# A change to a kernel

A Trainium2 kernel in Tile. Each change is traced through the code before it is run; then its result is given, and at the end why.

## The inputs

From the reference program:

~~~python
D_MODEL = 1024
BATCH = 1
SEQ = 512
DEPTH = 1
EPS = 1e-6
GLA_HEADS = 4
GLA_HDK = 48
GLA_HDV = 96
GLA_DK = GLA_HEADS * GLA_HDK
GLA_DV = GLA_HEADS * GLA_HDV
GLA_LR = 16
GLA_TAU = 16.0
GLA_CHUNK = 64
SB_HEADS = 6
SB_HD = 64
SB_W = SB_HEADS * SB_HD
SB_BLOCK = 128
POOL_WINDOWS = (2, 4, 8, 16)
POOL_GROUPS = 4
POOL_GC = 64
POOL_W = POOL_GROUPS * POOL_GC
POOL_MAX = 16
D_MIX = GLA_DV + SB_W + POOL_W
PROJ_SIZES = (GLA_DK, GLA_DK, GLA_DV, GLA_DV, GLA_LR, SB_W, SB_W, SB_W, POOL_W)
D_PROJ = GLA_DK * 2 + GLA_DV * 2 + GLA_LR + SB_W * 3 + POOL_W
MOE_GROUPS = 4
MOE_EPG = 8
N_EXPERTS = MOE_GROUPS * MOE_EPG
MOE_TOPK = 2
D_EXPERT = 256
PLE_DIM = 256
kernel_name = "hybrid_gla_stickbreak_pool_hmoe"
_drawn_inputs = setup_inputs
def setup_inputs(seed: int = 0) -> dict:
    key = jax.random.key(seed)
    ks = jax.random.split(key, 24)
    L, D = DEPTH, D_MODEL
    nrm = lambda k, shape, s: jax.random.normal(k, shape, jnp.float32) * s
    gain = lambda k, shape: 1.0 + 0.02 * jax.random.normal(k, shape, jnp.float32)
    return {
        "x": nrm(ks[0], (BATCH, SEQ, D), 1.0),
        "p": nrm(ks[1], (DEPTH, BATCH, SEQ, PLE_DIM), 1.0),
        "norm1_g": gain(ks[2], (L, D)),
        "w_in": nrm(ks[3], (L, D, D_PROJ), D ** -0.5),
        "gla_w_lr2": nrm(ks[4], (L, GLA_LR, GLA_DK), GLA_LR ** -0.5),
        "gla_b_lr": nrm(ks[5], (L, GLA_DK), 0.1),
        "gla_norm_g": gain(ks[6], (L, GLA_HDV)),
        "pool_w": nrm(ks[7], (L, POOL_GROUPS, POOL_GC, POOL_GC), POOL_GC ** -0.5),
        "pool_scale": gain(ks[8], (L, POOL_W)),
        "w_out": nrm(ks[9], (L, D_MIX, D), D_MIX ** -0.5),
        "norm2_g": gain(ks[10], (L, D)),
        "router_group_w": nrm(ks[11], (L, D, MOE_GROUPS), D ** -0.5),
        "router_group_b": nrm(ks[12], (L, MOE_GROUPS), 0.01),
        "router_exp_w": nrm(ks[13], (L, D, N_EXPERTS), D ** -0.5),
        "router_exp_b": nrm(ks[14], (L, N_EXPERTS), 0.01),
        "exp_w_gate": nrm(ks[15], (L, N_EXPERTS, D, D_EXPERT), D ** -0.5),
        "exp_w_up": nrm(ks[16], (L, N_EXPERTS, D, D_EXPERT), D ** -0.5),
        "exp_w_down": nrm(ks[17], (L, N_EXPERTS, D_EXPERT, D), D_EXPERT ** -0.5),
        "ple_norm_g": gain(ks[18], (L, D)),
        "ple_gate_w": nrm(ks[19], (L, D, D), D ** -0.5),
        "ple_gate_b": nrm(ks[20], (L, D), 0.01),
        "ple_proj_w": nrm(ks[21], (L, PLE_DIM, D), PLE_DIM ** -0.5),
        "final_norm_g": gain(ks[22], (D,)),
    }
def setup_inputs(seed=0):
    import zlib
    import numpy as np
    out = dict(_drawn_inputs(seed))
    spreads = {}
    factors = {'gla_norm_g': 14.157,
     'pool_scale': 11.63,
     'router_group_b': 8.0,
     'router_exp_b': 18.707,
     'ple_norm_g': 64.0,
     'ple_gate_b': 64.0,
     'final_norm_g': 8.01,
     'norm2_g': 4.388}
    for name, (base, spread) in spreads.items():
        noise = np.random.default_rng([zlib.crc32(name.encode()), seed]).standard_normal(out[name].shape)
        drawn = base * np.exp(spread * noise) if base else spread * noise
        out[name] = __import__('jax').numpy.asarray(drawn.astype(out[name].dtype))
    for name, factor in factors.items():
        out[name] = (out[name] * factor).astype(out[name].dtype)
    return out
~~~

## The kernel

This version passes the check below. Parts that the changes do not touch are left out, as marked.

~~~python
from contextlib import ExitStack, nullcontext
import concourse.bass as bass
import concourse.tile as tile
from concourse import mybir
from concourse._compat import with_exitstack
F32 = mybir.dt.float32
F32R = mybir.dt.float32r
BF = mybir.dt.bfloat16
I32 = mybir.dt.int32
U32 = mybir.dt.uint32
U8 = mybir.dt.uint8
AF = mybir.ActivationFunctionType
ALU = mybir.AluOpType
PSUM = bass.MemoryType.PSUM
P = 128
S = 512
D = 1024
NT = S // P
KC = D // P
EPS = 1e-6
NWP = 5
WO_EARLY = (4, 5, 6, 7)
WO_LATE = (3, 0, 1, 2)
W_IN = (384, 400, 384, 384, 256, 384, 384)
FILL = (8, 3, 0, 1, 0, 1, 0, 1, 0, 1, 1, 1, 4, 2, 2, 2, 9)
WORK = {4: (0, 3, 1), 5: (0, 3, 1), 6: (0, 3, 1), 7: (0, 3, 1), 8: (0, 1, 1),
        9: (1, 3, 1), 10: (1, 3, 1), 11: (1, 3, 1), 12: (0, 2, 1), 13: (1, 4, 1), 14: (1, 4, 1), 15: (1, 4, 1)}
AHEAD = 3
NR, NL = 4, 9
CLEAR = (7, 8, 9, 10)
CAP = 64
def bcast(ap, parts=P):
    return bass.AP(tensor=ap.tensor, offset=ap.offset, ap=[[0, parts]] + [list(a) for a in ap.ap])
class Banks:
    USES = {"pj": (0, 1, 2), "z": (3, 4, 5, 6), "po": (7,),
            "pe": (0, 1, 2), "gu": (0, 1), "dn": (2, 3), "sc": (4, 5), "s4": (4, 5, 2, 3), "pg": (0, 1, 2, 3),
            "xt": (6,), "ht": (7,), "dp": (2, 3), "z3": (4, 5, 6)}
    def __init__(self, pool):
        self.pool, self.n = pool, {}
    def __call__(self, name, use):
        i = self.n[use] = self.n.get(use, -1) + 1
        banks = self.USES[use]
        return self.pool.tile([P, 512], F32, name=name, tag=f"b{banks[i % len(banks)]}")
def rsqrt_cols(nc, pool, ms, n, tag, K):
    r = pool.tile([P, n], F32, name=tag, tag=tag, bufs=2)
    nc.gpsimd.tensor_tensor(r, ms, K["mhalf"][:, :n], ALU.pow)
    return r
def split(nc, h, l, src):
    nc.scalar.activation(h, src, AF.Copy)
    nc.vector.tensor_tensor(l, src, h.bitcast(F32), ALU.subtract)
def out_proj(nc, K, mixh, mixl, hf, t, ks):
# ... lines 52 to 54 left out
    for i, k in enumerate(ks):
        for a, b in ((mixh, 0), (mixh, 1), (mixl, 0)):
            nc.tensor.matmul(p, a[k][:, ts_], K["wo"][k][:, b, hs], start=(n == 0), stop=(n == 3 * len(ks) - 1))
            n += 1
        if i < len(ks) - 1:
            yield
    y = K["h1"][t][:, hs]
    nc.vector.tensor_tensor(y, y, p, ALU.add)
    yield
def mixers(ctx, tc, A, K, dbg):
    nc = tc.nc
    V, SC, PE, G = nc.vector, nc.scalar, nc.tensor, nc.gpsimd
    ident, mix, ps = K["ident"], K["mix"], K["ps"]
    sv = mix.tile([P, NT, 512], F32, name="sv", tag="m0")[:, :, :384]
    chunk = {}
    for i, js in ((3, (2, 3)), (1, (4, 5)), (2, (6, 7))):
        m = mix.tile([P, len(js), 2, S], F32R, name="mx", tag=f"m{i}")
# ... lines 72 to 76 left out
    pp = pctx.enter_context(tc.tile_pool(name="proj", bufs=1, side="left"))
    gectx = ExitStack()
    ge = gectx.enter_context(tc.tile_pool(name="ge", bufs=1, side="right"))
    gqT = ge.tile([P, 2, S], F32, name="gqT")
    gkT = ge.tile([P, 2, S], F32, name="gkT")
    gv = ge.tile([P, NT, 384], F32, name="gv")
    gs = ge.tile([P, NT, 384], F32, name="gs")
    sp = ge.tile([P, NT, 256], F32, name="sp")
    ntri = ge.tile([P, P], F32R, name="ntri")
    nones = ge.tile([P, P], F32R, name="nones")
    cum = ge.tile([P, P], F32R, name="cum")
    mask = ge.tile([P, 64], F32, name="mask")
    wlr2 = ge.tile([P, 256], F32, name="wlr2")
    wpool = ge.tile([P, 2, P], F32, name="wpool")
    pcol = ge.tile([P, 5], F32, name="pcol")
    pcorr = ge.tile([P, 2, 16], F32, name="pcorr")
    gng = ge.tile([P, 384], F32, name="gng")
    sbctx = ExitStack()
    sb = sbctx.enter_context(tc.tile_pool(name="sb", bufs=1, side="right"))
    half = lambda name: sb.tile([P, 16 + S], F32, name=name, tag="half", bufs=4)
    sqk = {}
    skl = K["eu"].tile([P, 3, S], F32R, name="skl", tag="u7")
    en = [0]
    def e_tile():
        n, en[0] = en[0] % 6, en[0] + 1
        return (gs, gv)[n // 3].rearrange("p t n -> p (t n)")[:, 512 * (n % 3):512 * (n % 3) + 512]
    def pj():
        return ps("pj", "pj")
    def pz():
        return ps("z", "z")
    xh = [pp.tile([P, S], F32R, name=f"xh{i}") for i in range(KC)]
    xl = [pp.tile([P, S], F32R, name=f"xl{i}") for i in range(KC)]
    g1 = pp.tile([P, KC], F32, name="g1")
    nc.scalar.dma_start(g1, A["norm1_g"])
    wp = []
    zeros = K["eu"].tile([P, 2048], F32, name="zero", tag="u6")
    G.memset(zeros[:, 256:], 0.0)
    def load_w(upto):
        with tc.high_priority() if len(wp) > 3 else nullcontext():
            while len(wp) < min(upto, 28):
                j, k0 = len(wp) // 4, 2 * (len(wp) % 4)
                raw = pp.tile([P, 2, 400], F32, name="wraw", tag="wraw", bufs=3)[:, :, :W_IN[j]]
                got = nc.sync.dma_start(raw, A["w_in"][j][:, k0:k0 + 2, :W_IN[j]])
                if len(wp) in CLEAR:
                    n = 256 * CLEAR.index(len(wp))
                    with tc.issue_after(got.ins):
                        nc.sync.dma_start(K["yd"][n:n + 256, :].rearrange("(p a) n -> p (a n)", a=2), zeros)
                w = pp.tile([P, 2, 2, 400], F32R, name="wp", tag="wp", bufs=NWP)[:, :, :, :W_IN[j]]
                split(nc, w[:, 0], w[:, 1], raw)
                wp.append(w)
    def piece(j, k):
        load_w(4 * j + k // 2 + NWP)
        w = wp[4 * j + k // 2]
        return w[:, 0, k % 2], w[:, 1, k % 2]
    xr = []
    for k in range(KC):
        tag, n = ("half", 4) if k < 7 else ("a", 2)
        xr.append(e_tile() if k < 3 else sb.tile([P, S], F32, name="xr", tag=tag, bufs=n))
# ... lines 135 to 144 left out
    with tc.issue_after(ld.ins):
        nc.sync.dma_start(ident, A["ident"])
        tri = sb.tile([P, 1280], F32, name="tri", tag="tl", bufs=2)[:, :256]
# ... lines 148 to 154 left out
    onec = pp.tile([P, 1], F32, name="onec")
    V.memset(onec, 1.0)
    ms = pp.tile([P, NT], F32, name="ms")
    rs = pp.tile([P, NT], F32, name="rs")
    R = pp.tile([P, S], F32, name="R")
    def warm(n):
        V.memset(zeros[:, :256], 0.0)
        z = zeros.bitcast(BF)[:, :512]
        p = pj()
        for _ in range(n):
            PE.matmul(p, z[:, :P], z, start=True, stop=True)
    def rms_cols():
        pm = ps("pm", "po")
        for t in range(NT):
            PE.matmul(pm[:, t:t + 1], xr[0][:, t * P:(t + 1) * P], onec, start=True, stop=True)
        V.tensor_scalar(ms, pm[:, :NT], 1.0 / D, EPS, ALU.mult, ALU.add)
        G.tensor_tensor(rs, ms, K["mhalf"][:, :NT], ALU.pow)
    def rms_row():
        pr = ps("pr", "po")
        for t in range(NT):
            PE.transpose(pr[:, t * P:(t + 1) * P], rs[:, t:t + 1].to_broadcast([P, P]), ident)
        SC.activation(R, pr, AF.Copy)
    def proj_T(j, blocks, at={}):
# ... lines 178 to 186 left out
        def rest():
            for (_, out, scale), q in zip(blocks, p):
                if isinstance(out, list):
                    for i, o in enumerate(out):
                        V.tensor_tensor(o, q[64 * i:64 * i + 64], R[64 * i:64 * i + 64], ALU.mult)
                elif scale is None:
                    V.tensor_tensor(out, q, R, ALU.mult)
                else:
                    V.scalar_tensor_tensor(out, q, scale, R, ALU.mult, ALU.mult)
        return rest
    def proj_tok(j, out, at={}, lr=None):
# ... lines 198 to 211 left out
    def sb_head(h, out):
# ... lines 213 to 215 left out
        th = sb.tile([P, 1280], F32R, name="th", tag="th", bufs=2)
        tl = sb.tile([P, 1280], F32R, name="tl", tag="tl", bufs=2)
        a = out[i0] = sb.tile([P, 1280], F32, name="a", tag="a", bufs=2)
        below = None
        def parts(o, n, t):
            V.tensor_copy(th[:, o:o + n], t[:, :n])
            V.tensor_tensor(tl[:, o:o + n], t[:, :n], th[:, o:o + n].bitcast(F32), ALU.subtract)
# ... lines 223 to 277 left out
    def pool_mix(c, u):
        w = [sb.tile([P, 1280], F32, name="pw", tag=("a", "tl")[c], bufs=2)[:, :16 + S] for _ in range(2)]
        cur = u
        steps = (1, 2) if c == 0 else (1, 2, 4, 8)
        for i, d in enumerate(steps):
            nxt = w[i % 2]
            lo = 64 if i == len(steps) - 1 else 0
            if lo:
                V.tensor_copy(nxt[:64, :], cur[:64, :])
# ... lines 287 to 296 left out
    def log_sigmoid(out, x, tmp):
        SC.activation(tmp, x, AF.Abs)
        SC.activation(tmp, tmp, AF.Exp, scale=-1.0)
        SC.activation(tmp, tmp, AF.Ln, bias=1.0)
        V.scalar_tensor_tensor(out, x, 0.0, tmp, ALU.min, ALU.subtract)
    def gate_decay():
        for t in range(NT):
            p = pz()[:, :256]
            r = slice(32 * t, 32 * t + 32)
            PE.matmul(p, lrT[r], wlr2[r], start=True, stop=True)
            log_sigmoid(sp[:, t], p, e_tile()[:, :256])
    def gate_silu(t):
        tmp, sig = (gl.tile([P, 384], F32, name=n, tag=n, bufs=2) for n in ("tmp", "sig"))
        log_sigmoid(sig, gs[:, t, :], tmp)
        SC.activation(sig, sig, AF.Exp)
        G.tensor_tensor(gs[:, t, :], gs[:, t, :], gng, ALU.mult)
        G.tensor_tensor(gs[:, t, :], gs[:, t, :], sig, ALU.mult)
    def qk(j, *which, at={}):
        src = [half("sq")[:, :S] for _ in which]
        out = proj_T(j, [(i, x, 0.125 if kind == "q" else None) for x, (i, kind, c) in zip(src, which)], at)
        def rest():
            out()
            for x, (i, kind, c) in zip(src, which):
                if c not in sqk:
                    sqk[c] = K["eu"].tile([P, 4, S], F32R, name="sqk", tag=f"u{4 + c}")
# ... lines 322 to 332 left out
        return rest
    with tc.manual_schedule(engines={mybir.EngineType.PE}):
        warm(9)
        rest = qk(0, (0, "q", 0), (1, "k", 0), (2, "q", 1), at={7: rms_cols})
# ... lines 337 to 366 left out
    for k in WO_EARLY:
        w = K["wo"][k] = K["eu"].tile([P, 2, D], F32R, name="wo", tag=f"u{k}")
        for hf in range(2):
            raw = pp.tile([P, 2, 400], F32, name="wraw", tag="wraw", bufs=3).rearrange("p k n -> p (k n)")[:, :512]
# ... lines 371 to 375 left out
    hp = ctx.enter_context(tc.tile_pool(name="hp", bufs=1, side="left"))
    K["hp"] = hp
    hh = [hp.tile([P, 2, D], F32, name=f"h1_{j}", tag=f"h{j}") for j in range(2)]
# ... lines 379 to 382 left out
    def fill(n):
        for _ in range(n):
            next(parts, None)
    gctx = ExitStack()
    gl = gctx.enter_context(tc.tile_pool(name="gl", bufs=1, side="right"))
    E1 = gl.tile([P, 2, S], F32, name="E1")
    spl, sph = (gl.tile([P, NT, 256], F32R, name="sp2", tag=tag) for tag in ("E2", "E3"))
    kot = sp
    spf = sp.rearrange("p t n -> p (t n)")
    att = [gl.tile([P, NT, 64], F32, name=f"att{h}") for h in range(4)]
    ST = mix.tile([P, 2, 7, 96], F32, name="ST", tag="m0")
    o = gv
    oms = gl.tile([P, NT, 4], F32, name="oms")
# ... lines 396 to 398 left out
    for t in range(NT):
        SC.activation(sph[:, t], sp[:, t], AF.Copy)
        V.tensor_tensor(spl[:, t], sp[:, t], sph[:, t].bitcast(F32), ALU.subtract)
    chunks = lambda a: a.rearrange("p (n s) -> p n s", s=64)
    hv = lambda a: a.rearrange("p (h v) -> p h v", h=4)
    pe = ExitStack()
    pe.enter_context(tc.manual_schedule(engines={mybir.EngineType.PE}))
    cums = []
    for c in range(2):
# ... lines 408 to 412 left out
    E2, E3 = (gl.tile([P, 2, S], F32, name=tag, tag=tag) for tag in ("E2", "E3"))
# ... lines 414 to 457 left out
    def heads(t):
# ... lines 459 to 477 left out
        V.tensor_tensor(o[:, t], gs[:, t], o[:, t], ALU.mult)
    def finish(t):
        p = ps("pt", "z")
        for c in range(3):
            PE.transpose(p[:, c * P:(c + 1) * P], o[:, t, c * P:(c + 1) * P], ident)
        pv = p[:, :384].rearrange("p (c n) -> p c n", c=3)
        ts_ = slice(t * P, (t + 1) * P)
        SC.activation(m[:, :, 0, ts_], pv[:, :2], AF.Copy)
        SC.activation(mixh[2][:, ts_], pv[:, 2], AF.Copy)
        V.tensor_tensor(m[:, :, 1, ts_], pv[:, :2], m[:, :, 0, ts_].bitcast(F32), ALU.subtract)
        V.tensor_tensor(mixl[2][:, ts_], pv[:, 2], mixh[2][:, ts_].bitcast(F32), ALU.subtract)
# ... lines 489 to 491 left out
    m = mix.tile([P, 2, 2, S], F32R, name="mx", tag="m0")
    for j in range(2):
        mixh[j], mixl[j] = m[:, j, 0], m[:, j, 1]
    for t in range(NT):
        finish(t)
        fill(FILL[13 + t])
    pe.close()
# ... lines 499 to 505 left out
def body(tc, A, out, dbg=None, stage=9):
    nc = tc.nc
    G = nc.gpsimd
    with ExitStack() as ctx:
        K = {}
        per = ctx.enter_context(tc.tile_pool(name="per", bufs=1, side="left"))
        K["mix"] = ctx.enter_context(tc.tile_pool(name="mix", bufs=1, side="right"))
        K["ident"] = per.tile([P, P], F32, name="ident")
        K["mhalf"] = per.tile([P, 16], F32, name="mhalf")
        G.memset(K["mhalf"], -0.5)
        K["eu"] = ctx.enter_context(tc.tile_pool(name="eu", bufs=1, side="left"))
        K["ps"] = Banks(ctx.enter_context(tc.tile_pool(name="ps", bufs=1, space=PSUM)))
        nc.scalar.preload_act_table_set("natural_log_exp_and_others")
        K["dram"] = ctx.enter_context(tc.tile_pool(name="dram", bufs=1, space=bass.MemoryType.DRAM))
        K["yd"] = K["dram"].tile([2 * S, D], F32, name="yd")
# ... lines 521 to 523 left out
def ffn(ctx, tc, A, K, mixh, mixl, out, dbg, stage):
    nc = tc.nc
    V, SC, PE, G = nc.vector, nc.scalar, nc.tensor, nc.gpsimd
    AX = mybir.AxisListType.X
    ident, mix = K["ident"], K["mix"]
    dram, yd = K["dram"], K["yd"]
    ul = ctx.enter_context(tc.tile_pool(name="ul", bufs=1, side="left"))
    cw = ctx.enter_context(tc.tile_pool(name="cw", bufs=1, side="left"))
    mw = ctx.enter_context(tc.tile_pool(name="mw", bufs=1, side="left"))
    ur = ctx.enter_context(tc.tile_pool(name="ur", bufs=1, side="right"))
    h1 = K["h1"]
    ring = [(ul, f"u{i}") for i in range(3, NL)] + [(K["eu"], f"u{k}") for k in WO_EARLY]
    ring += [(ul, "u2")] + [(ur, f"u{i}") for i in range(NR)]
    raw_slots = ring[NL - 4], (ul, "u2")
    wo_slots = [(ul, "u0"), (ul, "u1"), (mix, "m1"), (mix, "m2")]
    ring += wo_slots[:2]
    slot_of = {}
    def unit(dt, shape, slot=None):
        slot = slot or ring.pop(0)
        u = slot[0].tile(shape, dt, name="unit", tag=slot[1])
        slot_of[id(u)] = slot, u
        return u
    def free(*us):
        ring.extend(slot_of[id(u)][0] for u in us)
    def big(n, dt=F32, shape=(P, D)):
        return mw.tile(list(shape), dt, name="big", tag=f"big{n}")
    def xt_half(hf, dt=F32):
        return mw.tile([P, 4, P], dt, name="xT", tag=f"xT{hf}")
    order = ExitStack()
    order.enter_context(tc.manual_schedule(engines={mybir.EngineType.SP}))
    g2c = cw.tile([P, KC], F32, name="g2c")
    rw = cw.tile([P, KC, 36], F32, name="rw", tag="rw")
    rb = mw.tile([P, 36], F32, name="rb")
    cm = cw.tile([P, 3, P], BF, name="cm")
    io = cw.tile([P, 104], F32, name="io")
    g3c = cw.tile([P, KC], F32, name="g3c")
    stri, ones, identb = cm[:, 0], cm[:, 1], cm[:, 2]
    iota32, iota64 = io[:, 0:32], io[:, 32:96]
    cmf = cw.tile([P, 576], F32, name="cmf", tag="cmf")[:, :384]
    ps = K["ps"]
    wo = K["wo"]
    def load_wo():
        raws = [unit(F32, [P, 2, D], slot) for slot in raw_slots]
        for i, k in enumerate(WO_LATE):
            raw = raws[i // 2][:, i % 2]
            nc.sync.dma_start(raw, A["w_out"][k])
            wo[k] = unit(F32R, [P, 2, D], wo_slots[i])
            SC.activation(wo[k][:, 0], raw, AF.Copy)
            (V if i >= 2 else G).tensor_tensor(wo[k][:, 1], raw, wo[k][:, 0].bitcast(F32), ALU.subtract)
    def part(hf, t, ks):
        for _ in out_proj(nc, K, mixh, mixl, hf, t, ks):
            pass
    slab, loads = {}, []
    def load_units(m=96):
        while ring and m and len(slab) < 96:
            n, m = len(slab), m - 1
            n = n - n % 6 + (0, 3, 1, 4, 2, 5)[n % 6]
            slab[n] = unit(F32, [P, 2048])
            loads.append(nc.sync.dma_start(slab[n], A["w_exp"][n // 3, n % 3]).ins)
            if len(loads) > AHEAD:
                tc.add_manual_dep(loads[-1], loads[-1 - AHEAD].name,
                                  mybir.DependencyInfo(mybir.DependencyClass.Sync, mybir.DependencyReason.DATA))
    load_wo()
    load_units(6)
# ... lines 588 to 597 left out
    hd = dram.tile([S, D], F32, name="hd")
    Ab = mw.tile([P, NT, 40], BF, name="Ab")
    pre = mw.tile([P, NT, 4], F32, name="pre")
    pr_ = cw.tile([P, 576], F32, name="pr", tag="cmf")
# ... lines 602 to 604 left out
    gp = mw.tile([P, NT, 8], F32, name="gp")
    V.memset(gp, -3.0e38)
    def small(name, n, dt=F32, bufs=2):
        return mw.tile([P, n], dt, name=name, tag=name, bufs=bufs)
    def zt(name):
        return ps(name, "z")
    rt_in, rt_r = {}, {}
    def route_in(t, hf):
# ... lines 613 to 621 left out
        junk = mw.tile([P, 512], BF, name="junk", tag="hidT")
# ... lines 623 to 625 left out
    def logits(t, hf):
        ms2, hT, pl = rt_in[t]
        for k in range(4 * hf, 4 * hf + 4):
            PE.matmul(pl[:, :36], hT[hf][:, k % 4], rw[:, k], start=(k == 0), stop=(k == KC - 1))
# ... lines 630 to 669 left out
    def position(t):
        pp = ps("pp", "z3" if t > 1 else "z")
        for j in range(t):
            PE.matmul(pp[:, :36], ones, Ab[:, j, :36], start=(j == 0), stop=False)
        PE.matmul(pp[:, :36], stri, Ab[:, t, :36], start=(t == 0), stop=True)
        V.scalar_tensor_tensor(posA[:, t], Ab[:, t, :32], -1024.0, pp[:, :32], ALU.mult, ALU.add)
        SC.activation(pre[:, t], pp[:, 32:36], AF.Copy)
    def rms_parts(t):
        d = small("rp", 1)
        a = rt_r[t]
        for c in range(10, 13):
            V.tensor_copy(Rt[:, t, :, c:c + 1], a[:, None, :].to_broadcast([P, 16, 1]))
            if c < 12:
                V.tensor_tensor(d, a, Rt[:, t, 0, c:c + 1], ALU.subtract)
                a = d
    def weights(t, g8, e8, id2, c0):
# ... lines 686 to 700 left out
        V.scalar_tensor_tensor(cw, c0, wk[:, 0:1], c1, ALU.mult, ALU.add)
        rt = lambda i: Rt[:, t, :, 2 * i:2 * i + 2]
        pe = lambda a: a.rearrange("p (i e) -> p i e", e=2)
        V.tensor_copy(rt(0), pe(cw))
        V.tensor_tensor(pe(c0), pe(cw), rt(0), ALU.subtract)
# ... lines 706 to 708 left out
    halves = [(t, hf) for t in range(NT) for hf in range(2)]
    def run(steps, n=99):
        for _ in range(n):
            if next(steps, 0) == 0:
                return False
        return True
    with tc.manual_schedule(engines={mybir.EngineType.PE}):
        for hf in range(2):
            part(hf, 0, WO_LATE[:2])
        for n in range(len(halves) - 1):
            part(halves[n][1], halves[n][0], WO_LATE[2:] if n < 2 else WO_LATE)
            if n >= 2:
# ... lines 721 to 723 left out
            if n >= 2:
                t, hf = halves[n - 2]
                if hf:
                    run(route(t))
                    rms_parts(t)
                    load_units(2)
                    if t > 0:
                        position(t - 1)
                        run(weights(t - 1, *chosen[t - 1]))
                elif t > 1:
                    position(t - 1)
                    run(weights(t - 1, *chosen[t - 1]))
        with tc.manual_schedule(engines={mybir.EngineType.DVE}):
            last_part = out_proj(nc, K, mixh, mixl, 1, NT - 1, WO_LATE)
            run(last_part, 2)
            logits(NT - 2, 1)
            steps = [route(t) for t in (NT - 2, NT - 1)]
            run(steps[0], 7)
            run(last_part)
        ring.extend(((mix, "m3"), (mix, "m1"), (mix, "m2")))
        for hf in range(2):
            route_in(NT - 1, hf)
# ... lines 746 to 753 left out
    SL = mw.tile([P, 4, 14], F32, name="SL")
    wsl = mw.tile([P, 16], F32, name="wsl")
    rsl = mw.tile([P, 16], F32, name="rslot")
    idx = mw.tile([P, 16], I32, name="idx")
    idy = mw.tile([P, 16], I32, name="idy")
    xg2 = mix.tile([P, 2, D], F32, name="xg", tag="m0")
# ... lines 760 to 762 left out
    def slot_sums(i, c0, c1):
        p = ps("sl", "ht")
        for t in range(NT):
            PE.matmul(p[:, c0:c1], Dm[i][:, t].rearrange("p e s -> p (e s)"), Rt[:, t, i, c0:c1], start=(t == 0), stop=(t == NT - 1))
        V.tensor_copy(SL[:, i % 4, c0:c1], p[:, c0:c1])
    def one_hot(i, t):
        if t == 0:
            Dm[i] = mw.tile([P, NT, 2, 64], BF, name="Dm", tag="Dm")
        V.tensor_tensor(Dm[i][:, t], iota64[:, None, :].to_broadcast([P, 2, 64]),
                        posA[:, t, 2 * i:2 * i + 2, None].to_broadcast([P, 2, 64]), ALU.is_equal)
    def fetch(i):
        slot_sums(i, 6 if i < 2 else 0, 8 if i < 2 else 14 if i == 15 else 13)
        V.scalar_tensor_tensor(idx[:, i:i + 1], SL[:, i % 4, 6:7], 1024.0, SL[:, i % 4, 7:8], ALU.add, ALU.add)
        G.indirect_dma_start(out=xg[i % 2], out_offset=None, in_=hd,
                             in_offset=bass.IndirectOffsetOnAxis(ap=idx[:, i:i + 1], axis=0),
                             bounds_check=S - 1, oob_is_err=False)
    def slots_of(i):
        for t in range(NT):
            one_hot(i, t)
        fetch(i)
    def slot_weights(i):
        if i < 2:
            slot_sums(i, 0, 13)
        no = small("no", 1)
        V.tensor_tensor(no, SL[:, i % 4, 6:7], SL[:, i % 4, 7:8], ALU.add)
        for e in range(2):
            r = slice(64 * e, 64 * e + 64)
            V.tensor_reduce(wsl[r, i:i + 1], SL[r, i % 4, :6].rearrange("p (c e) -> p e c", e=2)[:, e], AX, ALU.add)
            V.scalar_tensor_tensor(idy[r, i:i + 1], SL[r, i % 4, 8 + e:9 + e], 1024.0, no[r], ALU.add, ALU.add)
        r, w = rsl[:, i:i + 1], wsl[:, i:i + 1]
        V.tensor_reduce(r, SL[:, i % 4, 10:13], AX, ALU.add)
        V.scalar_tensor_tensor(w, r, r, w, ALU.mult, ALU.mult)
    def one_hot_0(t):
        V.tensor_tensor(hot[:, t].rearrange("p (e s) -> p e s", e=2), iota64[:, None, :].to_broadcast([P, 2, 64]),
                        posA[:, t, 0:2, None].to_broadcast([P, 2, 64]), ALU.is_equal)
    x0 = []
    def spread(t):
        if t == 0:
            x0.extend(ps("x0", "dp") for _ in range(2))
        for c in range(KC):
            PE.matmul(x0[c // 4][:, c % 4 * P:(c % 4 + 1) * P], h1[t][:, c * P:(c + 1) * P], hot[:, t],
                      start=(t == 0 and c % 4 == 0), stop=(t == NT - 1), skip_group_check=True)
    def gather_T(i, hf):
        xTs[i, hf] = xt_half(hf)
        if i == 0:
            p = x0[hf]
        else:
            p = ps("xt", "dn" if hf else "xt")
            for k in range(4):
                PE.transpose(p[:, k * P:(k + 1) * P], xg[i % 2][:, (4 * hf + k) * P:(4 * hf + k + 1) * P], ident)
        V.tensor_tensor(xTs[i, hf], p.rearrange("p (a b) -> p a b", a=4),
                        g2c[:, 4 * hf:4 * hf + 4, None].to_broadcast([P, 4, P]), ALU.mult)
    hid_, out_, DTs = {}, {}, {}
    def gate_up(i, between):
        w = [[slab[6 * i + 3 * e + j] for j in range(3)] for e in range(2)]
        gu = ps("gu", "gu")
        for k in range(KC):
# ... lines 820 to 824 left out
        sg, hid = mw.tile([P, 256], F32, name="sg", tag="hidT"), cw.tile([P, 256], F32, name="hid", tag="rw")
# ... lines 826 to 831 left out
    def down(i, behind=lambda n: None):
        w, hid = hid_[i]
        pT = ps("ht", "ht")[:, :256].rearrange("p (f n) -> p f n", f=2)
        hT = mw.tile([P, 2, P], F32, name="hidT", tag="hidT")
# ... lines 836 to 842 left out
        for hf in range(2):
# ... lines 844 to 858 left out
        if i < 15:
            G.indirect_dma_start(out=yd, out_offset=bass.IndirectOffsetOnAxis(ap=idy[:, i:i + 1], axis=0), in_=o, in_offset=None,
                                 bounds_check=2 * S - 1, oob_is_err=False)
    order.enter_context(tc.manual_schedule(engines={mybir.EngineType.PE}))
    load_units(1)
    with tc.manual_schedule(engines={mybir.EngineType.DVE}):
        run(steps[0])
        for t in (0, 1):
            one_hot_0(t)
        logits(NT - 1, 1)
        run(steps[1], 3)
        position(NT - 2)
        spread(0)
        run(steps[1], 2)
        one_hot_0(NT - 2)
        spread(1)
        run(steps[1])
        for t in (NT - 2, NT - 1):
            rms_parts(t)
# ... lines 878 to 883 left out
        for hf in range(2):
            gather_T(0, hf)
        one_hot(1, NT - 1)
    ring.extend(((K["hp"], "h0"), (K["hp"], "h1")))
    load_units()
    def first():
        with tc.manual_schedule(engines={mybir.EngineType.DVE}):
            fetch(1)
            steps = [weights(t, *chosen[t]) for t in (NT - 2, NT - 1)]
            for w in steps:
                run(w, 1)
            for w in steps:
                run(w)
        with tc.issue_after(K["exp"].ins):
            SC.preload_act_table_set("sigmoid_and_others")
    perm_d = dram.tile([S, 1], I32, name="perm")
    perm, perm2 = (mw.tile([P, NT], I32, name=n) for n in ("perm1", "perm2"))
    off = mw.tile([P, 4], F32, name="off")
    def ranks():
        po = ps("of", "sc")
# ... lines 904 to 918 left out
    def rows_of(dst, src, ix, n):
        G.indirect_dma_start(out=dst, out_offset=None, in_=src, in_offset=bass.IndirectOffsetOnAxis(ap=ix, axis=0),
                             bounds_check=n - 1, oob_is_err=False)
    pl, eo = {}, []
    def ple_load():
        pl["p"], pl["w"] = unit(F32, [P, 2, D]), unit(F32, [P, 2, D])
        nc.sync.dma_start(pl["w"], A["ple_proj_w"])
        for t in range(NT):
            rows_of(pl["p"][:, 0, t * 256:t * 256 + 256], A["p"], perm[:, t:t + 1], S)
    def ple_steps(pT, n):
        for j in range(8):
            t, hf = j // 2, j % 2
            p = ps("pe", "sc")
            for c in range(0, 512, n):
                for k in range(2):
                    m = hf * 512 + c
                    PE.matmul(p[:, c:c + n], pT(t, k), pl["w"][:, k, m:m + n], start=(k == 0), stop=(k == 1))
                    if c + n == 512 and k:
                        SC.activation(eo[t // 2][:, t % 2, hf * 512:hf * 512 + 512], p, AF.Copy)
                    yield
    def ple_work():
        a, b = pl["p"][:, 0], pl["p"][:, 1]
        for j in range(2):
            p = ps("xt", "xt")
            for c in range(4):
                PE.transpose(p[:, c * P:(c + 1) * P], a[:, (4 * j + c) * P:(4 * j + c + 1) * P], ident)
            SC.activation(b[:, 512 * j:512 * j + 512], p, AF.Copy)
            yield
        yield from ple_steps(lambda t, k: b[:, (2 * t + k) * P:(2 * t + k + 1) * P], 512)
    gr, rows_ = [], []
    hs_, ys, T = {}, {}, {}
    def gate_load(j):
        gr.append(unit(F32, [P, 2, D]))
        nc.sync.dma_start(gr[j], A["ple_gate_w"][:, 2 * j:2 * j + 2])
    def rows_load():
        rows_.append(unit(F32, [P, 2, D]))
        nc.sync.dma_start(rows_[0][:, 0], bcast(A["ple_gate_b"]))
        nc.sync.dma_start(rows_[0][:, 1], bcast(A["final_norm_g"]))
        K["h3"] = unit(F32, [P, 4, 512])
    def load_h(j):
        u = unit(F32, [P, 2, D])
        for n in range(2):
            hs_[2 * j + n] = u[:, n]
            rows_of(u[:, n], hd, perm[:, 2 * j + n:2 * j + n + 1], S)
    def load_y(t):
        if t not in ys:
            ys[t] = unit(F32, [P, 2, D])
        for r, ix in enumerate((perm, perm2)):
            rows_of(ys[t][:, r], yd, ix[:, t:t + 1], 2 * S)
    def begin(t):
        T[t] = dict(h=hs_[t], x=unit(F32, [P, 2, D], slot_of[id(ys[t])][0]), e=eo[t // 2][:, t % 2], n=t)
    def add_y(t, rs=(0, 1)):
        for r in rs:
            V.tensor_tensor(hs_[t], hs_[t], ys[t][:, r], ALU.add)
    def mean_sq(ms, m):
        if ms is None:
            ms = small("msq", 1)
            V.tensor_scalar(ms, m, 1.0 / D, EPS, ALU.mult, ALU.add)
        else:
            V.scalar_tensor_tensor(ms, m, 1.0 / D, ms, ALU.mult, ALU.add)
        return ms
    def turn(q, hf):
        p = ps("xt", "xt")
        for k in range(4):
            PE.transpose(p[:, k * P:(k + 1) * P], q["h"][:, (4 * hf + k) * P:(4 * hf + k + 1) * P], ident)
        V.tensor_tensor(q["x"][:, 0, hf * 512:hf * 512 + 512].rearrange("p (a b) -> p a b", a=4),
                        p.rearrange("p (a b) -> p a b", a=4),
                        g3c[:, 4 * hf:4 * hf + 4, None].to_broadcast([P, 4, P]), ALU.mult)
    def rms(q):
        m2 = small("pm", 2)
        for hf in range(2):
            hs = slice(hf * 512, hf * 512 + 512)
            SC.activation(q["x"][:, 1, hs], q["h"][:, hs], AF.Square, accum_out=m2[:, hf:hf + 1])
        ms = mean_sq(mean_sq(None, m2[:, 0:1]), m2[:, 1:2])
        q["r"] = rsqrt_cols(nc, mw, ms, 1, "rsp", K)
    def prep(q):
        for hf in range(2):
            turn(q, hf)
        rms(q)
    def finish(q, store, pieces, bank):
        m, ms, ot = small("lm", 4), None, q["x"][:, 1]
        for j, (c0, n) in enumerate(pieces):
            hs = slice(c0, c0 + n)
            p = ps("pg", bank)[:, :n]
            for k in range(KC):
                PE.matmul(p, q["x"][:, 0, k * P:k * P + P], gr[k // 2][:, k % 2, hs], start=(k == 0), stop=(k == KC - 1))
                if k < KC - 1:
                    yield
            g = K["h3"][:, 2 * (q["n"] % 2) + c0 // 512, c0 % 512:c0 % 512 + n]
            V.scalar_tensor_tensor(g, p, q["r"], rows_[0][:, 0, hs], ALU.mult, ALU.add)
            SC.activation(g, g, AF.Sigmoid)
            V.tensor_tensor(g, g, q["e"][:, hs], ALU.mult)
            V.tensor_tensor(g, g, q["h"][:, hs], ALU.add)
            SC.activation(ot[:, hs], g, AF.Square, accum_out=m[:, j:j + 1])
            V.tensor_tensor(ot[:, hs], g, rows_[0][:, 1, hs], ALU.mult)
            ms = mean_sq(ms, m[:, j:j + 1])
            if j < len(pieces) - 1:
                yield
        r = rsqrt_cols(nc, mw, ms, 1, "rsl", K)
        SC.activation(ot[:, :384], ot[:, :384], AF.Copy, scale=r)
        V.tensor_scalar(ot[:, 384:], ot[:, 384:], r, None, ALU.mult)
        store(q, ot)
        yield
    def by_group(q, ot):
        G.indirect_dma_start(out=out, out_offset=bass.IndirectOffsetOnAxis(ap=perm[:, q["n"]:q["n"] + 1], axis=0), in_=ot, in_offset=None,
                             bounds_check=S - 1, oob_is_err=False)
    def tile_work(t):
        add_y(t)
        begin(t)
        for hf in range(2):
            turn(T[t], hf)
            yield
        rms(T[t])
        yield from finish(T[t], by_group, ((0, 512), (512, 512)), "sc")
    def all_work():
        yield from ple_work()
        free(pl["p"], pl["w"])
        for t in range(2):
            yield from tile_work(t)
    work = all_work()
    DT = {}
    def last_slots():
        ra = small("ra", 4)
        V.tensor_scalar(ra, iota32[:, :4], -64.0, SL[:, 15 % 4, 13:14], ALU.mult, ALU.add)
        V.tensor_scalar(ra, ra, -1025.0, None, ALU.add)
        d = xt_half(0, F32R)
        V.tensor_tensor(d.rearrange("p a (b s) -> p (a b) s", b=2)[:, :4], iota64[:, None, :].to_broadcast([P, 4, 64]),
                        ra[:, :, None].to_broadcast([P, 4, 64]), ALU.is_equal)
        DT.update({2: d[:, 0], 3: d[:, 1]})
    def scatter(t, hf):
        sc = ps("sc", "sc")
        for q in range(2):
            PE.matmul(sc, DT[t], out_[15][hf][q], start=(q == 0), stop=(q == 1))
        y = hs_[t][:, 512 * hf:512 * hf + 512]
        V.tensor_tensor(y, y, sc, ALU.add)
    ov = {}
    def beyond():
        cws = mw.tile([P, NT, 32], F32, name="cws", tag="Dm")
        cwe = cws.rearrange("p t (i e) -> p t i e", e=2)
        V.tensor_tensor(cwe, Rt[:, :, :, 0:2], Rt[:, :, :, 2:4], ALU.add)
        V.tensor_tensor(cwe, cwe, Rt[:, :, :, 4:6], ALU.add)
        V.scalar_tensor_tensor(cws, posA, CAP - 1024.0, cws, ALU.is_ge, ALU.mult)
        om, omx = mw.tile([P, 1], BF, name="om"), small("omx", 4)
        V.tensor_reduce(omx[:, 0:1], cws, mybir.AxisListType.XY, ALU.max)
        V.tensor_scalar(omx[:, 1:2], off[:, 2:3], float(P), None, ALU.is_lt)
        V.tensor_scalar(omx[:, 2:3], off[:, 3:4], 2.0 * P, None, ALU.is_lt)
        V.tensor_reduce(omx[:, 3:4], omx[:, :3], AX, ALU.max)
        V.tensor_scalar(om, omx[:, 3:4], 0.0, None, ALU.is_gt)
        ov.update(cws=cws, om=om)
    def count_beyond():
        on = ov["on"] = mw.tile([1, 1], I32, name="on")
        po = ps("pov", "xt")
        PE.matmul(po[:1, :1], ov["om"], ones[:, :1], start=True, stop=True)
        V.tensor_copy(on, po[:1, :1])
    def between(i):
        n = WORK.get(i, (0, 0, 0))[1]
        def go(k):
            if i == 0 and k == 0:
                first()
            if i == 1 and k == 6:
                ranks()
            if k == (0 if i else KC - 1) and i + 2 < 16:
                slots_of(i + 2)
            if k == 4 and i < 2:
                for t in range(NT):
                    one_hot(i, t)
            if k == (2 if i > 1 else 6):
                slot_weights(i)
            if k in (1, 3, 5, 6)[:n]:
                run(work, 1)
            if i in (8, 12) and k == 6:
                load_y(i // 4 - 2)
            if i == 15 and k == 2:
                beyond()
            if i == 15 and k == 5:
                last_slots()
        return go
    ends = ExitStack()
    for i in range(16):
        if i == 14:
            ends.enter_context(tc.manual_schedule(engines={mybir.EngineType.Activation, mybir.EngineType.DVE}))
        ahead, _, behind = WORK.get(i, (0, 0, 0))
        run(work, ahead)
        gate_up(i, between(i))
        free(*(slab[6 * i + n] for n in (0, 3, 1, 4)))
        if i == 15:
            break
        if i == 2:
            ple_load()
        if i == 3:
            eo += [unit(F32, [P, 2, D]) for _ in range(2)]
        if i == 5:
            for j in range(4):
                gate_load(j)
        if i == 7:
            rows_load()
            load_h(0)
        if i in (7, 11):
            ys[i // 4 - 1] = unit(F32, [P, 2, D])
        if i == 13:
            load_h(1)
        load_units()
        gather_T(i + 1, 1)
        run(work, behind)
        down(i, lambda n: gather_T(i + 1, 0))
        free(slab[6 * i + 2], slab[6 * i + 5])
        if i == 14:
            for t in (2, 3):
                load_y(t)
        load_units()
    run(work, WORK[15][2])
    def behind_down(n):
        if n < 2:
            add_y(2, (n,))
            run(work, 1)
    down(15, behind_down)
    for t in (2, 3):
        if t == 3:
            add_y(3)
        begin(t)
        for hf in range(2):
            scatter(t, hf)
        if t == 2:
            prep(T[2])
            count_beyond()
    run(work)
    steps = finish(T[2], by_group, ((0, 512), (512, 512)), "pg")
    run(steps, 10)
    prep(T[3])
    run(steps)
    run(finish(T[3], by_group, ((0, 512), (512, 256), (768, 256)), "pg"))
    free(slab[92], slab[95], *(T[t]["x"] for t in range(NT)))
    ends.close()
    order.close()
    n_over = nc.values_load(ov["on"][0:1, 0:1], min_val=0, max_val=P)
    def overflow(h, slots):
        ocd = dram.tile([32, P, NT], F32, name="ocd")
        for t in range(NT):
            nc.sync.dma_start(ocd.rearrange("e p t -> p e t")[:, :, t], ov["cws"][:, t])
        with tc.For_i(0, 32, 1) as e:
            w = [unit(F32, [P, 2048], slots[j]) for j in range(3)]
            for j in range(3):
                nc.sync.dma_start(w[j], A["w_exp"][bass.ds(e, 1), j].rearrange("o p n -> (o p) n"))
            oc = mw.tile([P, NT], F32, name="oc")
            nc.sync.dma_start(oc, ocd[bass.ds(e, 1)].rearrange("o p n -> (o p) n"))
            for t in range(NT):
                xr = unit(F32, [P, 2, D], slots[7])[:, 0]
                nc.sync.dma_start(xr, hd[t * P:(t + 1) * P, :])
                xT = [xt_half(hf) for hf in range(2)]
                for hf in range(2):
                    p = ps("xt", "xt")
                    for k in range(4):
                        PE.transpose(p[:, k * P:(k + 1) * P], xr[:, (4 * hf + k) * P:(4 * hf + k + 1) * P], ident)
                    V.tensor_tensor(xT[hf], p.rearrange("p (a b) -> p a b", a=4),
                                    g2c[:, 4 * hf:4 * hf + 4, None].to_broadcast([P, 4, P]), ALU.mult)
                gu = ps("gu", "gu")
                for k in range(KC):
                    PE.matmul(gu, xT[k // 4][:, k % 4], w[k // 4][:, 512 * (k % 4):512 * (k % 4) + 512], start=(k == 0), stop=(k == KC - 1))
                sg, hid = mw.tile([P, 256], F32, name="sg", tag="hidT"), cw.tile([P, 256], F32, name="hid", tag="rw")
                SC.activation(sg, gu[:, :256], AF.Sigmoid, scale=rt_r[t])
                SC.activation(hid, gu[:, :256], AF.Copy, scale=oc[:, t:t + 1])
                V.tensor_tensor(hid, hid, gu[:, 256:], ALU.mult)
                V.tensor_tensor(hid, hid, sg, ALU.mult)
                V.tensor_scalar(hid, hid, rt_r[t], rt_r[t], ALU.mult, ALU.mult)
                pT = ps("ht", "ht")[:, :256].rearrange("p (f n) -> p f n", f=2)
                hT = mw.tile([P, 2, P], F32, name="hidT", tag="hidT")
                for f in range(2):
                    PE.transpose(pT[:, f], hid[:, f * P:(f + 1) * P], ident)
                SC.activation(hT, pT, AF.Copy)
                for hf in range(2):
                    dn = ps("dn", "dn")
                    for f in range(2):
                        PE.matmul(dn, hT[:, f], w[2][:, 1024 * f + 512 * hf:1024 * f + 512 * hf + 512],
                                  start=(f == 0), stop=(f == 1))
                    y = h[t][:, 512 * hf:512 * hf + 512]
                    V.tensor_tensor(y, y, dn, ALU.add)
    def other_path():
        slots = ring[:9]
        assert len(slots) == 9
        hu = [unit(F32, [P, 2, D], slots[3 + j]) for j in range(2)]
        h = [hu[t // 2][:, t % 2] for t in range(NT)]
        o = unit(F32, [P, 2, D], slots[5])
        for hf in range(2):
            oh, ol = out_[15][hf]
            V.tensor_tensor(o[:, 0, 512 * hf:512 * hf + 512], oh.bitcast(F32), ol.bitcast(F32), ALU.add)
        G.indirect_dma_start(out=yd, out_offset=bass.IndirectOffsetOnAxis(ap=idy[:, 15:16], axis=0), in_=o[:, 0], in_offset=None,
                             bounds_check=2 * S - 1, oob_is_err=False)
        for t in range(NT):
            nc.sync.dma_start(h[t], hd[t * P:(t + 1) * P, :])
            y = unit(F32, [P, 2, D], slots[6])
            nc.sync.dma_start(y, yd.rearrange("(r n) d -> n r d", r=2)[t * P:(t + 1) * P])
            for r in range(2):
                V.tensor_tensor(h[t], h[t], y[:, r], ALU.add)
        overflow(h, slots)
        pT = unit(F32, [P, 2, D], slots[5])
        nc.sync.dma_start(pT[:, 0], A["pT"])
        pl["w"] = unit(F32, [P, 2, D], slots[6])
        nc.sync.dma_start(pl["w"], A["ple_proj_w"])
        run(ple_steps(lambda t, k: pT[:, 0, k * S + t * P:k * S + (t + 1) * P], 512))
        for t in range(NT):
            q = dict(h=h[t], x=unit(F32, [P, 2, D], slots[8]), e=eo[t // 2][:, t % 2], n=t)
            prep(q)
            run(finish(q, lambda q, ot: nc.sync.dma_start(out[q["n"] * P:(q["n"] + 1) * P, :], ot), ((0, 512), (512, 512)), "pg"))
    with tc.If(n_over > 0):
        other_path()
def pack(inp):
    import numpy as np
    f = np.float32
    g = {k: np.asarray(v) for k, v in inp.items()}
    d = {}
    x = g["x"].reshape(S, D)
    d["x"] = x
    d["xT"] = np.ascontiguousarray(x.T.reshape(KC, P, S))
    cols = lambda v: np.ascontiguousarray(v.reshape(-1, P).T)
    d["norm1_g"] = cols(g["norm1_g"])
    w = g["w_in"][0]
    sizes = (192, 192, 384, 384, 16, 384, 384, 384, 256)
    parts, off = [], 0
    for s in sizes:
        parts.append(w[:, off:off + s])
        off += s
    gq, gk, gvw, gow, glr, sq, sk, svw, pu = parts
    def pad48(a):
        return np.pad(a.reshape(-1, 4, 48), ((0, 0), (0, 0), (0, 16))).reshape(-1, 256)
    blk = lambda a, i: a[:, i * P:(i + 1) * P]
    head = lambda a, h: a[:, 48 * h:48 * h + 48]
    piece = lambda a, i: a[:, 144 + 16 * i:160 + 16 * i]
    gla = [head(gq, 0), piece(gq, 0), head(gq, 1), piece(gq, 1), head(gk, 0), piece(gk, 0), head(gk, 1), piece(gk, 1),
           head(gq, 2), piece(gq, 2), head(gk, 2), piece(gk, 2)]
    chunks = [[blk(sq, 0), blk(sk, 0), blk(sq, 1)], [svw, glr], [blk(sk, 1), blk(sq, 2), blk(sk, 2)], gla, [pu], [gvw], [gow]]
    d["w_in"] = np.zeros((7, P, KC, 400), f)
    for j, c in enumerate(chunks):
        d["w_in"][j, :, :, :W_IN[j]] = np.concatenate(c, 1).reshape(KC, P, W_IN[j]).transpose(1, 0, 2)
    wl = np.zeros((4, 32, 256), f)
    wl[:, :16] = pad48(g["gla_w_lr2"][0])
    wl[:, 16] = pad48(g["gla_b_lr"].reshape(1, 192))[0]
    d["w_lr2"] = wl.reshape(P, 256)
    wp = np.zeros((P, 2, P), f)
    for i in range(4):
        r = slice(64 * (i % 2), 64 * (i % 2) + 64)
        wp[r, i // 2, r] = g["pool_w"][0, i]
    d["pool_w"] = wp
    win = np.array([2, 4, 8, 16], f)
    wcol = np.repeat(win, 64).reshape(2, P)
    gain = np.where(np.arange(P) % 64 < 48, 48 ** -0.5, 0.0)
    d["pool_cols"] = np.concatenate([(1.0 / wcol).T, cols(g["pool_scale"]), gain[:, None]], 1).astype(f)
    tt = np.arange(1, 17, dtype=f)
    d["pool_corr"] = np.ascontiguousarray((wcol[:, :, None] / np.minimum(tt, wcol[:, :, None])).transpose(1, 0, 2)).astype(f)
    d["gla_g"] = np.tile(g["gla_norm_g"].reshape(-1), 4)
    i = np.arange(P)
    same = (i[:, None] // 64) == (i[None, :] // 64)
    below, chunk = i[:, None] <= i[None, :], same / 16.0
    d["triangles"] = np.concatenate([-(i[:, None] >= i[None, :]).astype(f), (chunk * below).astype(f)], 1)
    d["mask"] = (i[:, None] % 64 <= i[None, :64]).astype(f)
    d["w_out"] = g["w_out"][0].reshape(KC, P, D)
    d["norm2_c"] = cols(g["norm2_g"])
    rw = np.concatenate([g["router_group_w"][0], g["router_exp_w"][0]], 1)
    d["router_w"] = np.ascontiguousarray(rw.reshape(KC, P, 36).transpose(1, 0, 2))
    d["router_b"] = np.concatenate([g["router_group_b"][0], g["router_exp_b"][0]])
    cm = np.ones((P, 3, P), f)
    cm[:, 0] = i[:, None] < i[None, :]
    cm[:, 2] = np.eye(P)
    d["count_m"] = cm.reshape(P, 384)
    io = np.zeros((P, 104), f)
    io[:, :32] = np.arange(32)
    io[:, 32:96] = np.where(np.arange(64) < CAP, np.arange(64) - 1024, 9999)
    for t in range(NT):
        io[:, 96 + 2 * t] = i
        io[:, 97 + 2 * t] = 128 * t - 1024
    d["iotas"] = io
    d["p"] = g["p"][0, 0]
    d["pT"] = np.ascontiguousarray(g["p"][0, 0].T.reshape(2, P, S).transpose(1, 0, 2)).reshape(P, 2 * S)
    d["ple_proj_w"] = np.ascontiguousarray(g["ple_proj_w"][0].reshape(2, P, D).transpose(1, 0, 2))
    d["ple_gate_w"] = np.ascontiguousarray(g["ple_gate_w"][0].reshape(KC, P, D).transpose(1, 0, 2))
    d["ple_gate_b"] = g["ple_gate_b"][0]
    d["ple_norm_c"] = cols(g["ple_norm_g"])
    d["final_norm_g"] = g["final_norm_g"]
    ex = np.empty((32, 3, P, 4, 512), f)
    for n, o in (("exp_w_gate", 0), ("exp_w_up", 256)):
        ex[:, :2, :, :, o:o + 256] = g[n][0].reshape(32, 2, 4, P, 256).transpose(0, 1, 3, 2, 4)
    ex[:, 2] = g["exp_w_down"][0].reshape(32, 2, P, D).transpose(0, 2, 1, 3).reshape(32, P, 4, 512)
    d["w_exp"] = ex.reshape(32, 3, P, 2048)
    d["ident"] = np.eye(P, dtype=f)
    return d
_NAMES = ("x", "p", "norm1_g", "w_in", "gla_w_lr2", "gla_b_lr", "gla_norm_g", "pool_w", "pool_scale", "w_out",
          "norm2_g", "router_group_w", "router_group_b", "router_exp_w", "router_exp_b", "exp_w_gate", "exp_w_up",
          "exp_w_down", "ple_norm_g", "ple_gate_w", "ple_gate_b", "ple_proj_w", "final_norm_g")
def kernel(**inputs):
    import numpy as np
    import concourse.bacc as bacc
    from concourse.bass_utils import run_bass_kernel_spmd
    nc = bacc.Bacc("TRN2", target_bir_lowering=False, num_devices=1)
    packed = pack({n: inputs[n] for n in _NAMES})
    arrays, A = {}, {}
    for n, a in packed.items():
        a = np.ascontiguousarray(a)
        arrays[f"in_{n}_dram"] = a
        A[n] = nc.dram_tensor(f"in_{n}_dram", a.shape, mybir.dt.from_np(a.dtype), kind="ExternalInput").ap()
    out = nc.dram_tensor("out_0_dram", (S, D), F32, kind="ExternalOutput").ap()
    with tile.TileContext(nc, schedule_with_timeline_sim=True) as tc:
        body(tc, A, out)
    r = run_bass_kernel_spmd(nc, [arrays], core_ids=[0])
    return r.results[0]["out_0_dram"].reshape(1, S, D)
~~~

## The check

Each version is built for the chip and then run in the instruction-level simulator with its race detector on. The run must end, and the outputs must be finite and agree with the reference within bounds. A version can fail by a data race, a semaphore race, a deadlock, NaN or inf, wrong values, a read of memory that it has not written, or a refusal by the build. The simulator fills memory that was never written with NaN and refuses most reads of bytes that still belong to an earlier tile. Tile gives a tile its slot at its first write; tiles of one tag take their slots in the order in which the code first writes them, while other ready work may be reordered; a deadlock over slots is found when the kernel is built. The race detector takes semaphore waits and drains, with what follows from them, as order. Queue order serves between TensorE's matmuls and transposes, except in the row-tile case below; on another engine it does not order a compute instruction's write after an earlier compute instruction's read, whatever the distance. It also counts as data races, when nothing orders them, two engines on one PSUM bank and 32-partition quadrant, reads included; two matmuls from different row tiles of one tiling mode into one bank and quadrant; and two Pool instructions in which different Q7 cores both read or both write the same 16 partitions, the cores being counted from each operand's start partition. A wait on an engine's compute instruction covers its earlier compute instructions. Most reads of SBUF or PSUM bytes last written under another tensor's name are refused, padding included.

## Change 1, to the kernel above

~~~diff
--- before.py
+++ after.py
@@ -1147,7 +1147,7 @@
     prep(T[3])
     run(steps)
     run(finish(T[3], by_group, ((0, 512), (512, 256), (768, 256)), "pg"))
-    free(slab[92], slab[95], *(T[t]["x"] for t in range(NT)))
+    free(slab[92], slab[95])
     ends.close()
     order.close()
     n_over = nc.values_load(ov["on"][0:1, 0:1], min_val=0, max_val=P)
@@ -1193,8 +1193,8 @@
                     y = h[t][:, 512 * hf:512 * hf + 512]
                     V.tensor_tensor(y, y, dn, ALU.add)
     def other_path():
-        slots = ring[:9]
-        assert len(slots) == 9
+        slots = ring[:8]
+        assert len(slots) == 8, len(slots)
         hu = [unit(F32, [P, 2, D], slots[3 + j]) for j in range(2)]
         h = [hu[t // 2][:, t % 2] for t in range(NT)]
         o = unit(F32, [P, 2, D], slots[5])
@@ -1215,10 +1215,12 @@
         pl["w"] = unit(F32, [P, 2, D], slots[6])
         nc.sync.dma_start(pl["w"], A["ple_proj_w"])
         run(ple_steps(lambda t, k: pT[:, 0, k * S + t * P:k * S + (t + 1) * P], 512))
-        for t in range(NT):
-            q = dict(h=h[t], x=unit(F32, [P, 2, D], slots[8]), e=eo[t // 2][:, t % 2], n=t)
-            prep(q)
-            run(finish(q, lambda q, ot: nc.sync.dma_start(out[q["n"] * P:(q["n"] + 1) * P, :], ot), ((0, 512), (512, 512)), "pg"))
+        with tc.manual_schedule(engines={mybir.EngineType.DVE}):
+            qs = [dict(h=h[t], x=unit(F32, [P, 2, D], slot_of[id(T[t]["x"])][0]), e=eo[t // 2][:, t % 2], n=t) for t in range(NT)]
+            for q in qs:
+                prep(q)
+            for q in qs:
+                run(finish(q, lambda q, ot: nc.sync.dma_start(out[q["n"] * P:(q["n"] + 1) * P, :], ot), ((0, 512), (512, 512)), "pg"))
     with tc.If(n_over > 0):
         other_path()
 def pack(inp):
~~~

### Trace

1. The diff, in order.
   - Hunk 1: `free(slab[92], slab[95])` no longer returns the four slots of `T[t]["x"]` to `ring`.
   - Hunk 2: `slots = ring[:8]`, with the assert on 8. This touches the tile slots of `other_path`.
   - Hunk 3: the last loop of `other_path` is split. Four `q` dicts are made with `x` in the slot of `T[t]["x"]`, then come four `prep`s, then four `finish`es, under a manual schedule of DVE. It touches tags `pm`, `msq`, `rsp`, `lm`, `rsl`, banks `xt` and `pg`, and `K["h3"]`.

2. Does `ring` still hold eight slots?
   - Printed supply: `ul` u3 to u8 is 6, `eu` u4 to u7 is 4, `ul` u2 is 1, `ur` is NR = 4, and `wo_slots[:2]` is 2, making 17. The `mix` m3, m1, m2 extension adds 3 and `hp` h0, h1 adds 2, making 22.
   - Held at the end: `eo` 2, `gr` 4, `rows_` 1, `K["h3"]` 1, `load_h` 2, `ys` 4 (reused by `begin` for `x`), making 14. `pl["p"]` and `pl["w"]` were freed inside `all_work`.
   - Slabs: the four of each trip go back after `gate_up`, and two after `down`. For i = 15 the last two are 92 and 95, freed in hunk 1.
   - 22 - 14 = 8, so on the printed lines the assert holds exactly. Some neighbouring lines are left out, and nothing is guessed about them.

3. Is any index past the list? Uses are `slots[j]` for j = 0..2, `slots[3 + j]` for 3 and 4, `slots[5]`, `slots[6]` and `slots[7]`. The only use of `slots[8]` was in the removed loop. This closes.

4. Is `slot_of[id(T[t]["x"])][0]` a valid slot, and is it private? `unit` stores `slot_of[id(u)] = slot, u`, which keeps `u` alive, so the id is stable and item 0 is the (pool, tag) pair. `begin` gave each `x` the slot of `ys[t]`. Four different `ys` make four different slots, none of them in `ring` now, so they are disjoint from `slots[0..7]`. The shape `[P, 2, D]` F32 is the same. The old `x` is last read by the `by_group` DMA, and the new tile waits for that release. In the new tile, half 0 is written by `turn`, and half 1 by the Square activations in `rms` and again in `finish`, before each is read. No stale read arises here.

5. PSUM in the new order: `turn` takes `ps("xt", "xt")`, bank 6, one slot. Each tile is transposed and then read by one DVE instruction, so eight turns follow one another. `finish` takes `pg` with banks 0 to 3, written by the matmuls and read once by `scalar_tensor_tensor`. Neither bank use holds anything across `prep`s.

6. The small tiles are the places where four `prep`s in a row differ from one `prep` and one `finish`. Which live on past `prep`?
   - `m2 = small("pm", 2)`: two slots, read only by the two `mean_sq` calls of the same `prep`. The slot is free again before the third `prep` needs it.
   - `msq`: `mean_sq(None, ...)` makes one tile per `prep`, and the second call updates it in place. Its last reader is the Pool `pow` in `rsqrt_cols`.
   - `rsp`: `r = pool.tile([P, n], F32, name=tag, tag=tag, bufs=2)`, one per `prep`. Its readers are `V.scalar_tensor_tensor(g, p, q["r"], ...)` in `finish`, once for j = 0 and once for j = 1.

   So four `rsp` tiles are wanted while the tag has two slots.

7. By hand, `prep` 0 and 1: `msq0` and `msq1` take the two `msq` slots, and `pow` writes `r0` and `r1` into the two `rsp` slots. After those `pow`s both `msq` slots are released.
   `prep` 2: DVE does its two turns and writes `msq2`. The `pow` that writes `r2` needs an `rsp` slot, and both are held by `r0` and `r1`, whose readers are all in `finish`. It waits on Pool.
   `prep` 3: DVE writes `msq3` into the second `msq` slot. Its `pow`, for `r3`, comes after `r2` in the order of first writes and waits too.

8. Does DVE get stuck, or can it go on to `finish(qs[0])` and release `r0`? No DVE instruction of `prep` 2 or 3 reads `r2` or `r3`, so DVE reaches `finish(qs[0])`. The shortage of `rsp` alone would therefore resolve once both pieces of `finish(qs[0])` had read `r0`.
   Piece j = 0 on DVE, in order: `scalar_tensor_tensor` reading `r0`, the multiply by `q["e"]`, the add of `q["h"]`, the multiply by `rows_`, then `ms = mean_sq(ms, m[:, j:j + 1])` with `ms` None. That call makes a fresh `small("msq", 1)`, a fifth tile of the tag.
   Its slots are held by `msq2` and `msq3`. `msq2` is released after the `pow` of `r2`, and `msq3` after the `pow` of `r3`. Neither `pow` has run.

9. The cycle, closed.
   - The `mean_sq` write of j = 0 waits for `msq2` or `msq3`.
   - `msq2` waits for the `pow` into `r2`.
   - That `pow` waits for `r0` or `r1` to be released.
   - `r0` is released only after the j = 1 `scalar_tensor_tensor` of `finish(qs[0])`. `r1` is read only in `finish(qs[1])`, later still.
   - Under `tc.manual_schedule(engines={mybir.EngineType.DVE})` DVE keeps the code's order, and j = 1 stands after the `mean_sq` of j = 0.

   Could j = 1 be moved ahead? The manual schedule on DVE is what forbids it. Could a third slot exist? `small` defaults to `bufs=2` and nothing passes more for `msq`, while `rsqrt_cols` writes `bufs=2` outright.

10. Does the earlier code avoid this? In the main path `prep(T[3])` comes while only `r` of T[2] is live, so at most two `rsp` tiles are held. The removed loop held one. The shortage is new.

11. Remaining places. `lm` and `rsl` are each made and used within one `finish`. `K["h3"]` slices go by `q["n"] % 2`, with reuse two tiles later, tracked by Tile. The output DMA of each `q` reads its own `x`. No further fault shows.

12. Weighing: the ring count comes out at exactly eight and the new `x` slots are private. The first fault met is the slot cycle between `msq` and `rsp`, with DVE held in code order. It lies in code that is always built, whether or not the `If` is taken at run time, so the expected result is a deadlock over slots found when the kernel is built. The residual risk is the left-out lines changing the ring count, which would show as the assert instead.

Verdict before the run: it deadlocks (chance of passing: 4 in 100).

### Result

The version deadlocked.

~~~text
DeadlockException: Deadlock detected!
Tile rsp_4839 (needed by I-4840, InstTensorTensor from kernel.py::46) is waiting for a slot of tag 'rsp' (without tag= or offset=, a tile's tag is its name) of pool 'mw' (bufs=2); all of that tag's slots are held by rsp_4799, rsp_4819.
Tile msq_4877 (needed by I-4878, InstTensorScalarPtr from kernel.py::976) is waiting for a slot of tag 'msq' (without tag= or offset=, a tile's tag is its name) of pool 'mw' (bufs=2); all of that tag's slots are held by msq_4836, msq_4856.
Tile pg_4957 (needed by I-4958, InstMatmult from kernel.py::1004) is waiting for a slot of tag 'b2' of pool 'ps' (bufs=1); all of that tag's slots are held by pg_4879.
Tile pg_4979 (needed by I-4980, InstMatmult from kernel.py::1004) is waiting for a slot of tag 'b3' of pool 'ps' (bufs=1); all of that tag's slots are held by pg_4901.
Tile pg_4996 (needed by I-4997, InstMatmult from kernel.py::1004) is waiting for a slot of tag 'b0' of pool 'ps' (bufs=1); all of that tag's slots are held by pg_4918.
If the tiles on a line above must be live at the same time, raise bufs= for their tag or give some of them another tag.
  line 1320, in kernel: with tile.TileContext(nc, schedule_with_timeline_sim=True) as tc:
~~~

## Trying a fix

Steps 7 to 9 found it: rsp_4839 is the third prep's r, held off by rsp_4799 and rsp_4819; msq_4877 is the first finish's, held off by msq_4836 and msq_4856. The pg lines follow from it. A repair must cap live rsp tiles at two; reordering does so without SBUF.

~~~diff
--- before.py
+++ after.py
@@ -1218,8 +1218,9 @@
         with tc.manual_schedule(engines={mybir.EngineType.DVE}):
             qs = [dict(h=h[t], x=unit(F32, [P, 2, D], slot_of[id(T[t]["x"])][0]), e=eo[t // 2][:, t % 2], n=t) for t in range(NT)]
-            for q in qs:
-                prep(q)
-            for q in qs:
-                run(finish(q, lambda q, ot: nc.sync.dma_start(out[q["n"] * P:(q["n"] + 1) * P, :], ot), ((0, 512), (512, 512)), "pg"))
+            prep(qs[0])
+            for t in range(NT):
+                if t + 1 < NT:
+                    prep(qs[t + 1])
+                run(finish(qs[t], lambda q, ot: nc.sync.dma_start(out[q["n"] * P:(q["n"] + 1) * P, :], ot), ((0, 512), (512, 512)), "pg"))
     with tc.If(n_over > 0):
         other_path()
~~~

Each prep still stands one tile ahead, with private x slots and DVE in code order. The r of prep t + 1 takes the slot released by finish t - 1, and every msq waits only for a pow whose inputs and slot are available. No tile or byte is added. What remains is a fault hidden behind the deadlock, perhaps in the reuse of x slots inside the If; their releases precede it, so that weighs little. Chance of passing: 89 in 100.

The patched version passed the check.

The run confirms that the cycle is gone and that the build and the check found nothing else; no printed line shows whether `n_over > 0` held, so the run may not have entered `other_path`. The patched version was not run on a chip. The patch cures the fault for the check and gives up all four `prep`s standing before the first `finish`. "A repair must cap live rsp tiles at two" is false: a third slot for `rsp`, or for `msq`, would also break the cycle, if SBUF has room.

## Why change 1 failed

The rule, from the message: a new tile waits while all slots of its tag are held. It becomes a deadlock when every instruction that would release one of those slots must come, by a fixed engine order or a dependency, after the waiting write itself or, as here, after a write that waits for a slot of another tag, all of whose releases wait in turn for the first tile. The removed loop finished each tile before preparing the next, so one `q["r"]` was live at a time, and DVE had no manual schedule there.

On a chip. The build stops while the instructions are being ordered, so no program exists and nothing reaches a chip.

The trace in hindsight. The forecast was right, by the right cause. Step 6 found the shortage, steps 8 and 9 closed the cycle, and the message names both tags with the holders predicted. The result of the change alone did not settle whether step 4's private `x` slots are sound, but the patched version keeps those lines, builds and passes; whether its run executed them depends on `n_over`, which is not printed. Step 2's count rested on the printed lines alone; the message shows a slot deadlock and not the assert, and since the assert demands exactly what `ring[:8]` yields, at least eight slots were there.

To carry over. When a loop of prepare-then-use is split into all prepares followed by all uses, count for each small tag how many tiles stay live across the boundary against its `bufs`, and check whether a fixed engine order or a dependency puts the releasing read behind the waiting write itself, or behind a write that needs another held slot whose release waits in turn for the first.
